# A change to a kernel

A Trainium2 kernel in Tile. Each change is traced through the code before it is run; then its result is given, and at the end why.

## The inputs

From the reference program:

~~~python
D_MODEL = 1024
BATCH = 1
SEQ = 256
DEPTH = 2
GRID_W = 64
CTX_LEN = 256
N_EVEN = (DEPTH + 1) // 2
N_ODD = DEPTH // 2
EPS = 1e-6
A_CH = D_MODEL // 2
CONV_K = 31
B_CH = D_MODEL // 2
B_HEADS = 8
B_HD = B_CH // B_HEADS
CHUNK = 128
IN_E = 2 * A_CH + 2 * B_CH
QK_NOPE = 128
QK_ROPE = 64
V_HD = 128
MLA_HEADS = D_MODEL // V_HD
Q_RANK = 384
KV_RANK = 256
IN_O = Q_RANK + KV_RANK + QK_ROPE
ROPE_AXIS = QK_ROPE // 2
ROPE_FREQS = ROPE_AXIS // 2
ROPE_BASE = 10000.0
Q_BLOCK = 128
ATTN_SCALE = (QK_NOPE + QK_ROPE) ** -0.5
D_FF = 2816
N_EXPERTS = 8
TOP_K = 2
D_EXPERT = 3584
kernel_name = 'hybrid_conv_gmlp_mla_moe_dit'
_drawn_inputs = setup_inputs
def setup_inputs(seed: int = 0) -> dict:
    key = jax.random.key(seed)
    ks = iter(jax.random.split(key, 64))
    def nrm(shape, s=1.0):
        return jax.random.normal(next(ks), shape, jnp.float32) * s
    def gain(shape):
        return 1.0 + nrm(shape, 0.02)
    D = D_MODEL
    return {
        'x': nrm((BATCH, SEQ, D)),
        'c': nrm((BATCH, D)),
        'ctx': nrm((BATCH, CTX_LEN, D)),
        'c_ctx': nrm((D,)),
        'w_ada': nrm((DEPTH, D, 6 * D), 0.5 * D ** -0.5),
        'b_ada': nrm((DEPTH, 6 * D), 0.02),
        'norm_g': gain((DEPTH, 2, D)),
        'e_w_in': nrm((N_EVEN, D, IN_E), D ** -0.5),
        'e_conv_w': nrm((N_EVEN, CONV_K, A_CH), CONV_K ** -0.5),
        'e_conv_b': nrm((N_EVEN, A_CH), 0.02),
        'e_ln_a_g': gain((N_EVEN, A_CH)),
        'e_ln_a_b': nrm((N_EVEN, A_CH), 0.02),
        'e_ln_v_g': gain((N_EVEN, B_CH)),
        'e_ln_v_b': nrm((N_EVEN, B_CH), 0.02),
        'e_w_s': nrm((N_EVEN, B_HEADS, CHUNK, CHUNK), CHUNK ** -0.5),
        'e_b_s': gain((N_EVEN, B_HEADS, CHUNK)),
        'e_w_out': nrm((N_EVEN, A_CH + B_CH, D), (A_CH + B_CH) ** -0.5),
        'e_ffn_w1': nrm((N_EVEN, D, D_FF), D ** -0.5),
        'e_ffn_w3': nrm((N_EVEN, D, D_FF), D ** -0.5),
        'e_ffn_w2': nrm((N_EVEN, D_FF, D), D_FF ** -0.5),
        'o_w_in': nrm((N_ODD, D, IN_O), D ** -0.5),
        'o_g_q': gain((N_ODD, Q_RANK)),
        'o_g_kv': gain((N_ODD, KV_RANK)),
        'o_w_uq': nrm((N_ODD, Q_RANK, MLA_HEADS * (QK_NOPE + QK_ROPE)), Q_RANK ** -0.5),
        'o_w_ukv': nrm((N_ODD, KV_RANK, MLA_HEADS * (QK_NOPE + V_HD)), KV_RANK ** -0.5),
        'o_w_o': nrm((N_ODD, MLA_HEADS * V_HD, D), (MLA_HEADS * V_HD) ** -0.5),
        'o_router': nrm((N_ODD, D, N_EXPERTS), D ** -0.5),
        'o_exp_w1': nrm((N_ODD, N_EXPERTS, D, D_EXPERT), D ** -0.5),
        'o_exp_w3': nrm((N_ODD, N_EXPERTS, D, D_EXPERT), D ** -0.5),
        'o_exp_w2': nrm((N_ODD, N_EXPERTS, D_EXPERT, D), D_EXPERT ** -0.5),
        'final_g': gain((D,)),
    }
def setup_inputs(seed=0):
    import zlib
    import numpy as np
    out = dict(_drawn_inputs(seed))
    spreads = {}
    factors = {'ctx': 2.992,
     'norm_g': 3.029,
     'e_conv_b': 8.0,
     'e_ln_a_g': 22.596,
     'e_ln_a_b': 25.029,
     'e_ln_v_g': 8.0,
     'e_ln_v_b': 8.0,
     'e_b_s': 8.0,
     'o_g_q': 8.0,
     'o_g_kv': 8.0,
     'final_g': 19.71}
    for name, (base, spread) in spreads.items():
        noise = np.random.default_rng([zlib.crc32(name.encode()), seed]).standard_normal(out[name].shape)
        drawn = base * np.exp(spread * noise) if base else spread * noise
        out[name] = __import__('jax').numpy.asarray(drawn.astype(out[name].dtype))
    for name, factor in factors.items():
        out[name] = (out[name] * factor).astype(out[name].dtype)
    return out
~~~

## The kernel

This version passes the check below. Parts that the changes do not touch are left out, as marked.

~~~python
from contextlib import ExitStack
import numpy as np
import concourse.bacc as bacc
import concourse.bass as bass
import concourse.tile as tile
from concourse import mybir
from concourse.bass_utils import run_bass_kernel_spmd
from concourse._compat import with_exitstack
F32 = mybir.dt.float32
F32R = mybir.dt.float32r
I32 = mybir.dt.int32
AF = mybir.ActivationFunctionType
ALU = mybir.AluOpType
AX = mybir.AxisListType
PSUM = bass.MemoryType.PSUM
P = 128
D = 1024
KD = D // P
TX = 256
# ... lines 20 to 26 stand in the diff
FF_CUT = (0, 8, 15, 22)
HEADS = 8
ATTN_SCALE = 192 ** -0.5
N_EXP = 8
# ... lines 31 to 37 stand in the diff
_PRM = {}
_at = 0
for _n, _w in (("cc", 16), ("ng", 64), ("bada", 192), ("cw", 4 * CONV_K), ("cb", 4), ("lag", 4), ("lab", 4),
               ("gq", 3), ("gkv", 2), ("fg", 8), ("rt", 64)):
    _PRM[_n] = (_at, _w)
# ... lines 43 to 46 left out
for _n, _w in (("ident", 128), ("tri", 128), ("iota", 128), ("lt", 64)):
# ... lines 48 to 52 left out
for _n, _w in (("cos", 256), ("sin", 256), ("both", 256), ("fold", 128), ("swap", 128), ("first", 1)):
# ... lines 54 to 56 left out
class Stream:
    def __init__(self, nc, pool, specs, loads_ahead, splits_ahead):
        self.nc, self.pool = nc, pool
        self.specs = specs
        self.loads_ahead, self.splits_ahead = loads_ahead, splits_ahead
        self.raws = {}
        self.order = []
        for s in specs:
            if s[1] not in self.order:
                self.order.append(s[1])
        self.pos = {k: i for i, k in enumerate(self.order)}
        self.last = {}
        for i, s in enumerate(specs):
            self.last[s[1]] = i
        self.src = {s[1]: s[2] for s in specs}
        self.at = {s[0]: i for i, s in enumerate(specs)}
        self.loaded = 0
        self.split = 0
        self.done = {}
        self.extra = None
        self.lent = {}
    def more_room(self, pool, n):
        self.extra, self.n_extra, self.since = pool, n, self.loaded
    def load_to(self, n):
        while self.loaded < min(n, len(self.order)):
            key = self.order[self.loaded]
            src = self.src[key]
            w = src.shape[1]
            pool, bufs = self.pool, ROOMS
            if self.extra and (self.loaded - self.since) % (ROOMS + self.n_extra) < self.n_extra:
                pool, bufs = self.extra, self.n_extra
            raw = pool.tile([P, ROOM], F32, tag="raw", name=f"raw{self.loaded}", bufs=bufs)
            n_dma = 2 if self.loaded in (2, 3) or len(self.order) - self.loaded <= LATE else 1
            for i in range(n_dma):
                c = slice(i * w // n_dma, (i + 1) * w // n_dma)
                self.nc.sync.dma_start(raw[:, c], src[:, c])
            self.raws[key] = raw
            self.loaded += 1
    def split_to(self, n):
        while self.split < min(n, len(self.specs)):
            name, key, _, off, size, exact = self.specs[self.split]
            self.load_to(self.pos[key] + 1)
            raw = self.raws[key][:, off : off + size]
            if exact:
                self.done[name] = raw
            else:
                if name in self.lent:
                    wh, wl = self.lent.pop(name)
                else:
                    wh = self.pool.tile([P, 1024], F32R, tag="wh", name=f"wh{self.split}")
                    wl = self.pool.tile([P, 1024], F32R, tag="wl", name=f"wl{self.split}")
                self.nc.scalar.copy(wh[:, :size], raw)
                self.nc.vector.tensor_sub(wl[:, :size], raw, wh[:, :size].bitcast(F32))
                self.done[name] = (wh, wl)
            if self.last[key] == self.split:
                del self.raws[key]
            self.split += 1
    def get(self, name):
        i = self.at[name]
        self.load_to(self.pos[self.specs[i][1]] + 1 + self.loads_ahead)
        self.split_to(i + 1 + self.splits_ahead)
        return self.done.pop(name)
def weight_order(w):
    specs = []
    def chunk(key, src, parts, exact=False):
        at, n = 0, 0
        while parts:
            piece, size = [], 0
            while parts and size + parts[0][1] <= ROOM:
                piece.append((parts[0][0], size, parts[0][1]))
                size += parts.pop(0)[1]
            for name, off, cols in piece:
                specs.append((name, (key, n), src[:, at : at + size], off, cols, exact))
            at, n = at + size, n + 1
    def ada(l, *cs):
        for c in cs:
            chunk(("ada", l, c), w["ada"][l, c], [(f"ada{l}_{c}_{h}", 2048) for h in range(2)], True)
    ada(0, 0)
    chunk(("win", 0), w["win"][0], [(f"win0{m}", 1024) for m in range(4)])
    ada(0, 1, 2, 3)
    chunk(("win", 1), w["win"][1], [(f"win1{m}", 1024) for m in range(4)])
    ada(0, 4, 5)
# ... lines 139 to 147 stand in the diff
        n = len(specs)
        chunk(("ffn", i), w["f13"][i], [(f"f{h}_{2 * i + f}", 1024) for f in range(2) for h in (1, 3)])
        ffn[2 * i], ffn[2 * i + 1] = specs[n : n + 2], specs[n + 2 : n + 4]
        del specs[n:]
    specs += ffn.pop(0) + ffn.pop(1)
    for t in range(3):
        for f in range(FF_CUT[t], FF_CUT[t + 1]):
            specs += ffn.pop(f, [])
        nk = FF_CUT[t + 1] - FF_CUT[t]
        for g in range(2):
            chunk(("f2", t, g), w[f"f2{t}"][g], [(f"f2_{t}_{4 * g + m}", nk * P) for m in range(4)])
    chunk("owin_kv", w["owkv"], [(f"owkv{m}", 1024) for m in range(3)])
    ada(1, 3, 4, 5)
    chunk("owin_q", w["owq"], [(f"owq{m}", 1024) for m in range(3)])
    ada(1, 6, 7)
    late = []
    for p in range(4):
        chunk(("pair", p), w["opair"][p], [(f"qr{p}", 384), (f"k{p}", 512), (f"qn{p}", 768), (f"v{p}", 512)])
        if p:
            late.append(specs.pop())
            specs += late[p - 2 : p - 1]
            ada(1, 7 + p)
    specs.append(late[2])
    for g in range(2):
        chunk(("wo", g), w["wo"][g], [(f"wo{4 * g + m}", 1024) for m in range(4)])
    ada(1, 11)
    steps = [(e, j) for e in range(N_EXP) for j in range(N_J)]
    def second(e, j):
        chunk(("e2", e, j), w["e2"][e, j], [(f"e2_{e}_{j}_{f}", 1024) for f in range(4)])
    for i, (e, j) in enumerate(steps):
# ... lines 178 to 182 left out
        for h in range(2):
            chunk(("e13", e, j, h), w["e13"][e, j, h], [(f"e13_{e}_{j}_{4 * h + k}", 1024) for k in range(4)])
        if i and not end:
            second(*steps[i - 1])
    specs += held
    second(*steps[-1])
    return specs
@with_exitstack
def trunk(ctx: ExitStack, tc, w, out, taps=None):
# ... lines 192 to 198 stand in the diff
    n_mm = [0]
    def bank(kind="mm"):
        if kind == "mm":
            i = n_mm[0] % 6
            n_mm[0] += 1
            kind = "A" if i < 4 else "B"
        bufs = {"A": 4, "B": 2, "C": 2}[kind]
        return ps.tile([P, 512], F32, tag=kind, bufs=bufs, name=f"bank{kind}")
    def scratch(dtype=F32):
        return tmp.tile([P, T], dtype, tag="tmp", name="scratch")
    def mm3(acc, wh, wl, ah, al, first, last):
        nc.tensor.matmul(acc, wh, ah, start=first, stop=False)
        nc.tensor.matmul(acc, wh, al, start=False, stop=False)
        nc.tensor.matmul(acc, wl, ah, start=False, stop=last)
    def hilo(hi, lo, src):
        nc.scalar.copy(hi, src)
        nc.vector.tensor_sub(lo, src, hi.bitcast(F32))
    def tap(name, ap):
        if name in taps:
            nc.sync.dma_start(taps[name], ap)
    prm = const.tile([P, N_PRM], F32, name="prm")
    nc.sync.dma_start(prm, w["prm"])
    right = ExitStack()
    xp = right.enter_context(tc.tile_pool(name="xp", bufs=1, side="right"))
# ... lines 223 to 229 stand in the diff
    def prm_(n):
        return prm[:, _PRM[n][0] : _PRM[n][0] + _PRM[n][1]]
    def cst_(n):
        return cst[:, _CST[n][0] : _CST[n][0] + _CST[n][1]]
    ident = cst_("ident")
    eps = const.tile([P, 1], F32, name="eps")
    nc.vector.memset(eps, EPS)
    ones = const.tile([P, P], F32, name="ones")
# ... lines 238 to 266 stand in the diff
        return l, c, acc, rows
    def ada_finish(l, c, acc, rows):
        for b in range(4):
            nc.tensor.transpose(acc[:, b * P : (b + 1) * P], rows[:, b * P : (b + 1) * P], ident)
        parts = acc.rearrange("p (b q r) -> p b r q", b=4, q=4)[:, :, :2, :]
        nc.vector.tensor_reduce(out=adaT[:, l, c], in_=parts, axis=AX.X, op=ALU.add)
        nc.vector.tensor_add(adaT[:, l, c], adaT[:, l, c], bada[:, l, c])
        s, c6 = c // 6, c % 6
        if c6 < 4:
            k = slice(2 * c6, 2 * c6 + 2)
            nc.vector.scalar_tensor_tensor(out=gsc[:, l, s, k, :], in0=adaT[:, l, c, 2:4, :], scalar=1.0,
                                           in1=ng[:, l, s, k, :], op0=ALU.add, op1=ALU.mult)
    def ada(l, *chunks):
        last = None
        for c in chunks:
            now = ada_sums(l, c)
            if last:
                ada_finish(*last)
            last = now
        ada_finish(*last)
# ... lines 287 to 289 left out
    class Sum:
        def __init__(self, n):
            self.n, self.acc, self.last = n, None, None
        def square(self, ap):
            if self.acc is None:
                self.acc = small.tile([P, T], F32, tag="sum", name="sum", bufs=2)[:, : self.n]
                nc.scalar.activation(self.acc, ap, AF.Square)
            else:
                if self.last is not None:
                    nc.vector.tensor_add(self.acc, self.acc, self.last)
                self.last = scratch()[:, : self.n]
                nc.scalar.activation(self.last, ap, AF.Square)
        def roots(self, count, then=None):
            nt = self.n // P
            t = bank("C")
            for j, part in enumerate((self.acc, self.last)):
                for i in range(nt):
                    nc.tensor.matmul(t[:, i : i + 1], part[:, i * P : (i + 1) * P], ones[:, 0:1],
                                     start=(i == 0 and j == 0), stop=(i == nt - 1 and j == 1))
            r = small.tile([P, 8], F32, tag="root", name="root")
            nc.scalar.activation(r[:, :nt], t[:, :nt], AF.Sqrt, bias=eps, scale=1.0 / count)
            if then:
                ready_for(then, r)
            nc.vector.reciprocal(r[:, 4 : 4 + nt], r[:, :nt])
            return r[:, 4 : 4 + nt]
        def rstd(self, count, then=None, between=None):
            r = self.roots(count, then)
            if between:
                between()
            out = bank()[:, : self.n]
            for i in range(self.n // P):
                nc.tensor.matmul(out[:, i * P : (i + 1) * P], r[:, i : i + 1].to_broadcast([P, P]), ident,
                                 start=True, stop=True)
            return out
    def outer(names, hi, lo, n_tok=T):
        accs = [bank() for _ in names]
        parts = [ws.get(nm) for nm in names]
        cut = KD - 3
        for k in range(cut):
            for acc, (wh, wl) in zip(accs, parts):
                mm3(acc[:, :n_tok], wh[:, k * P : (k + 1) * P], wl[:, k * P : (k + 1) * P], hi(k), lo(k), k == 0, False)
        for m, (acc, (wh, wl)) in enumerate(zip(accs, parts)):
            for k in range(cut, KD):
                mm3(acc[:, :n_tok], wh[:, k * P : (k + 1) * P], wl[:, k * P : (k + 1) * P], hi(k), lo(k), False, k == KD - 1)
            yield m, acc
    def one(name, hi, lo, n_tok, nk=KD):
        acc = bank()
        wh, wl = ws.get(name)
        for k in range(nk):
# ... lines 339 to 350 stand in the diff
            nc.vector.scalar_tensor_tensor(out=lo[:, c], in0=n[:, c], scalar=shift(l, s, k, r), in1=hi[:, c].bitcast(F32),
                                           op0=ALU.add, op1=ALU.subtract)
    def residual(k, acc, s):
        for r in range(2):
# ... lines 355 to 367 stand in the diff
        return [hq.tile([P, 4, T], F32R, tag="hq", name="hq") for _ in range(4)]
    def operand():
        h = quads()
        return (lambda k: h[k // 4][:, k % 4, :]), (lambda k: h[2 + k // 4][:, k % 4, :])
# ... lines 372 to 377 stand in the diff
        tap_l = mix.tile([P, CONV_K], F32R, name="tap_l")
        half = CONV_K // 2
        nc.gpsimd.memset(pad[:, :, :, :half], 0.0)
        nc.gpsimd.memset(pad[:, :, :, half + TX :], 0.0)
        cv = mix.tile([P, 4, T], F32, name="cv")
        u = mix.tile([P, 4, T], F32, name="u")
        cw = prm_("cw").rearrange("p (m j) -> p m j", m=4)
        hilo(tap_h, tap_l, cw[:, 3, :])
        mean_w = mix.tile([P, P], F32, name="mean_w")
        nc.gpsimd.memset(mean_w, 1.0 / 512)
        taps_left = []
        def pair(ap):
            return ap.rearrange("p (r t) -> p r t", r=2)
        def tap_step(m, j):
            o, i = pair(cv[:, m, :]), pad[:, m, :, j : j + TX]
            if j == (PE_TAPS if m == 3 else 0):
                nc.vector.tensor_scalar(out=o, in0=i, scalar1=cw[:, m, j : j + 1], scalar2=prm_("cb")[:, m : m + 1],
                                        op0=ALU.mult, op1=ALU.add)
            else:
                nc.vector.scalar_tensor_tensor(out=o, in0=i, scalar=cw[:, m, j : j + 1], in1=o,
                                               op0=ALU.mult, op1=ALU.add)
        def glu(m, val, gate):
            sg = scratch()
            nc.scalar.activation(sg, gate, AF.Sigmoid)
            nc.vector.tensor_mul(pad[:, m, :, half : half + TX], pair(val), pair(sg))
# ... lines 403 to 420 stand in the diff
        got = {}
        accs = [bank() for _ in range(4)]
        parts = []
# ... lines 424 to 443 stand in the diff
            got[m] = one(f"win1{m}", hi, lo, T)
            if m == 0:
                nc.sync.dma_start(ws_t, w["ws"])
                nc.sync.dma_start(bc, w["bc"])
                nc.sync.dma_start(cst[:, P:], w["cst"][:, P:])
            if m % 2:
                glu(2 + m // 2, got[m - 1], got[m])
            fill(6)
        ada(0, 4, 5)
        vacc = [bank() for _ in range(4)]
        for q in range(4):
            wh, wl = ws.get(f"winv{q}")
            for kk in range(2):
                k = 2 * q + kk
                c = slice(kk * 512, (kk + 1) * 512)
                for t in range(4):
                    tk = slice(t * P, (t + 1) * P)
                    nc.tensor.matmul(vacc[t], hi(k)[:, tk], wh[:, c], start=(k == 0), stop=False)
# ... lines 462 to 491 stand in the diff
            for t in range(4):
                for hd in (2 * m, 2 * m + 1):
                    o = 64 * (hd % 2)
                    nc.tensor.matmul(sacc[o : o + 64, t * P : (t + 1) * P], vs[t][:, hd * 64 : (hd + 1) * 64],
                                     ws_t[:, hd, :], start=True, stop=True, tile_position=(0, o))
            s = scratch()
            bb = bc[:, 2, m * P : (m + 1) * P].unsqueeze(1).to_broadcast([P, 4, P])
# ... lines 499 to 512 stand in the diff
                nc.vector.tensor_add(cv[:, 3, :], cv[:, 3, :], acc3)
            nc.tensor.matmul(mean, mean_w, cv[:, m, :], start=(m == 0), stop=(m == 3))
        var = Sum(T)
# ... lines 516 to 541 stand in the diff
    hi, lo = operand()
    modulated(0, rstd, 0, 1, hi(0), lo(0))
    ada_finish(*due[0])
    due.append(ada_sums(1, 2))
    modulated(1, rstd, 0, 1, hi(1), lo(1))
    ada_finish(*due[1])
    for k in range(2, KD):
        modulated(k, rstd, 0, 1, hi(k), lo(k))
    ada_finish(*due[2])
    with tc.tile_pool(name="ffn", bufs=1, side="right", reuse_waits="tile") as fp:
        gh = fp.tile([P, 8, T], F32R, name="gh")
        gl = fp.tile([P, 8, T], F32R, name="gl")
        def act(i, a1, a3):
            s = scratch()
            nc.scalar.activation(s, a1, AF.Silu)
            g = scratch()
            nc.vector.tensor_mul(g, s, a3)
            hilo(gh[:, i, :], gl[:, i, :], g)
            return s
        st = Sum(T)
        for t in range(3):
            f0, f1 = FF_CUT[t], FF_CUT[t + 1]
            f = f0
            if t == 0:
                got = []
                for m, acc in outer(["f1_0", "f3_0", "f1_1", "f3_1"], hi, lo):
                    got.append(acc)
# ... lines 569 to 583 left out
    due = [ada_sums(1, 3)]
    rstd = st.rstd(D, None, lambda: due.append(ada_sums(1, 4, "mm")))
    hi, lo = operand()
# ... lines 587 to 596 left out
    lp = right.enter_context(tc.tile_pool(name="lp", bufs=1, side="right", reuse_waits="tile"))
# ... lines 598 to 607 left out
    with tc.tile_pool(name="latent", bufs=1, side="left", reuse_waits="tile") as lt:
# ... lines 609 to 611 left out
        for m, acc in outer([f"owkv{m}" for m in range(3)], hi, lo):
# ... lines 613 to 634 left out
        due = [ada_sums(1, 6)]
# ... lines 636 to 644 left out
    op = left.enter_context(tc.tile_pool(name="heads", bufs=1, side="left", reuse_waits="tile"))
    att = ExitStack()
    late = att.enter_context(tc.tile_pool(name="late", bufs=2, side="left", reuse_waits="tile"))
    ap = att.enter_context(tc.tile_pool(name="att", bufs=2, side="left", reuse_waits="tile"))
    o_h = op.tile([P, HEADS, TX], F32R, name="o_h")
    o_l = op.tile([P, HEADS, TX], F32R, name="o_l")
    def project(p):
        wh, wl = ws.get(f"qr{p}")
        turn = bank()
# ... lines 654 to 658 left out
        wh, wl = ws.get(f"k{p}")
# ... lines 660 to 676 left out
        wh, wl = ws.get(f"qn{p}")
        acc = bank()
# ... lines 679 to 712 left out
    def values(p):
        wh, wl = ws.get(f"v{p}")
# ... lines 715 to 729 left out
    def attend(p, probs, v_h, v_l):
        for b in range(2):
            pt_h = late.tile([P, 4, TX], F32R, tag="pt_h", name="pt_h")
            pt_l = late.tile([P, 4, TX], F32R, tag="pt_l", name="pt_l")
            for qt in range(2):
                tp = bank("C")
                for t in range(4):
                    nc.tensor.transpose(tp[:, t * P : (t + 1) * P], probs[2 * b + qt][:, t * P : (t + 1) * P], ident)
                c = slice(qt * P, (qt + 1) * P)
                hilo(pt_h[:, :, c], pt_l[:, :, c], tp.rearrange("p (t q) -> p t q", t=4))
            if b == 0 and p < 3:
                extra = ada_sums(1, 8 + p, "mm")
            acc = bank()[:, :TX]
            hd = slice(b * P, (b + 1) * P)
            for t in range(4):
                mm3(acc, v_h[:, t, hd], v_l[:, t, hd], pt_h[:, t, :], pt_l[:, t, :], t == 0, t == 3)
            hilo(o_h[:, 2 * p + b, :], o_l[:, 2 * p + b, :], acc)
        if p < 3:
            ada_finish(*extra)
# ... lines 749 to 755 left out
        if p:
            v = values(p)
        o = attend(p, probs, *v)
    att.close()
    right.close()
    more = right.enter_context(tc.tile_pool(name="more", bufs=1, side="right", reuse_waits="tile"))
    ws.more_room(more, MORE)
    def third():
        return more.tile([P, 2, D], F32R, tag="xe", name="xe", bufs=1)
    early = third()
    ws.lent["e13_0_0_3"] = early[:, 0, :], early[:, 1, :]
    rt = prm_("rt").rearrange("p (k e) -> p k e", k=KD)
    route = ExitStack()
    rp = route.enter_context(tc.tile_pool(name="route", bufs=1, side="right", reuse_waits="tile"))
    acc = bank("C")
    for k in range(KD):
        nc.tensor.matmul(acc[:N_EXP, :1], rt[:, k, :], shift(1, 1, k, 0), start=(k == 0), stop=(k == KD - 1))
    col = rp.tile([N_EXP, 1], F32, name="col")
    nc.vector.tensor_copy(col, acc[:N_EXP, :1])
    nc.tensor.matmul(acc[:, :N_EXP], col.to_broadcast([N_EXP, P]), ident[:N_EXP, :N_EXP], start=True, stop=True)
# ... lines 776 to 780 left out
    raw_lg = bank("C")
    st = Sum(TX)
    ready_for(AF.Sqrt, o)
    def logits(k):
        for t in range(2):
            nc.tensor.matmul(raw_lg[:, t * 8 : t * 8 + 8], x1[:, k, t * P : (t + 1) * P], rtg[:, k, :],
                             start=(k == 0 and t == 0), stop=(k == KD - 1 and t == 1))
    for m in range(KD):
        acc = one(f"wo{m}", lambda k: o_h[:, k, :], lambda k: o_l[:, k, :], TX)
        if m == KD - 1:
            ws.split_to(ws.at["e13_0_0_3"] + 1)
        nc.vector.scalar_tensor_tensor(out=x1[:, m, :], in0=acc[:, :TX], scalar=gated(1, 0, m, 0),
                                       in1=x1[:, m, :], op0=ALU.mult, op1=ALU.add)
        st.square(x1[:, m, :])
        nc.scalar.activation(xg[:, m, :], x1[:, m, :], AF.Copy, scale=gain(1, 1, m, 0))
        if 0 < m <= 7:
            logits(m - 1)
    tap("att", x1)
    left.close()
    mo = left.enter_context(tc.tile_pool(name="moe", bufs=1, side="left", reuse_waits="tile"))
    tok_h = mo.tile([P, 2, D], F32R, name="tok_h")
    tok_l = mo.tile([P, 2, D], F32R, name="tok_l")
# ... lines 803 to 808 left out
    turned_x = [[bank() for _ in range(2)] for _ in range(2)]
    def turn_x(k):
        for t in range(2):
            nc.tensor.transpose(turned_x[t][k // 4][:, k % 4 * P : (k % 4 + 1) * P], xg[:, k, t * P : (t + 1) * P], ident)
    in_order = ExitStack()
    in_order.enter_context(tc.manual_schedule(engines={mybir.EngineType.PE, mybir.EngineType.Activation, mybir.EngineType.DVE}))
    for k in range(0, 4):
        turn_x(k)
    r = st.roots(D)
    for k in range(7, 8):
        logits(k)
    for t in range(2):
        nc.vector.scalar_tensor_tensor(out=lg[:, t, :], in0=raw_lg[:, t * 8 : t * 8 + 8], scalar=r[:, t : t + 1], in1=base,
                                       op0=ALU.mult, op1=ALU.add)
# ... lines 823 to 863 left out
            r = small.tile([P, 8], F32, tag="root", name="root")
# ... lines 865 to 883 left out
        acc = bank("C")
# ... lines 885 to 894 left out
    with tc.tile_pool(name="exp", bufs=2, side="right", reuse_waits="tile") as ep:
# ... lines 896 to 899 left out
            return ep.tile([P, 2, D], F32R, tag="xe", name="xe", bufs=2) if n_slots[0] % 3 else third()
        def hots(p):
            G = ep.tile([P, 2, 2, CAP], F32R, tag="G", name="G", bufs=1)
# ... lines 903 to 906 left out
        def gather(p):
            xe = [slots().rearrange("p h (k s) -> p h k s", k=KD) for _ in range(2)]
# ... lines 909 to 920 left out
        def spread(p):
            G, tp = Gs.pop(p), bank("C")
# ... lines 923 to 939 left out
        ws.splits_ahead = 3
# ... lines 941 to 960 left out
        def up(e, j):
            xe = xes[e]
            a1, a3 = ps.tile([P, 512], F32, tag="A", bufs=4, name="a1"), ps.tile([P, 512], F32, tag="A", bufs=4, name="a3")
            for k in range(KD):
                wh, wl = ws.get(f"e13_{e}_{j}_{k}")
# ... lines 966 to 978 left out
        def turn(g, last=False):
            tp = bank("C")
# ... lines 981 to 990 left out
        def down(e, j, t_h, t_l, fs=range(4)):
            if j == 0:
                ys[e] = [ps.tile([P, 512], F32, tag="B", bufs=2, name="yb") for _ in range(2)]
            yb = ys[e]
            for f in fs:
                wh, wl = ws.get(f"e2_{e}_{j}_{f}")
                first, last = j == 0 and f == 0, j == N_J - 1 and f == 3
# ... lines 998 to 1081 left out
        def overflow():
            G = ep.tile([P, 2, 2, CAP], F32R, tag="G", name="G", bufs=1)[:, 0].bitcast(F32)
# ... lines 1084 to 1086 left out
            xe, y = room[:, 0, :].rearrange("p (k s) -> p k s", k=KD), room[:, 1, :]
            def places(e, first):
                tp = bank("C")
# ... lines 1090 to 1098 left out
            for e in range(N_EXP):
# ... lines 1100 to 1112 left out
                for j in range(N_J):
                    a1, a3 = bank("A"), bank("A")
                    for k in range(KD):
                        if k % 2 == 0:
                            raw = wp.tile([P, ROOM], F32, tag="raw", name="raw", bufs=ROOMS)
# ... lines 1118 to 1125 left out
                    tp = bank("C")
# ... lines 1127 to 1129 left out
                    for f in range(4):
                        if f % 2 == 0:
                            raw = wp.tile([P, ROOM], F32, tag="raw", name="raw", bufs=ROOMS)
# ... lines 1133 to 1180 left out
def _tiles(wt, cols):
    wt = wt[:, cols] if cols is not None else wt
# ... lines 1183 to 1187 left out
def layouts(x, c, ctx, c_ctx, w_ada, b_ada, norm_g, e_w_in, e_conv_w, e_conv_b, e_ln_a_g, e_ln_a_b, e_ln_v_g, e_ln_v_b,
# ... lines 1189 to 1221 left out
    for t in range(3):
        wt = e_ffn_w2[0][FF_CUT[t] * P : FF_CUT[t + 1] * P]
# ... lines 1224 to 1257 left out
~~~

## The check

Each version is built for the chip and then run in the instruction-level simulator with its race detector on. The run must end, and the outputs must be finite and agree with the reference within bounds. A version can fail by a data race, a semaphore race, a deadlock, NaN or inf, wrong values, a read of memory that it has not written, or a refusal by the build. The simulator fills memory that was never written with NaN and refuses most reads of bytes that still belong to an earlier tile. Tile gives a tile its slot at its first write; tiles of one tag take their slots in the order in which the code first writes them, while other ready work may be reordered; a deadlock over slots is found when the kernel is built.

## Change 1, to the kernel above

~~~diff
--- before.py
+++ after.py
@@ -20,7 +20,7 @@
 T = 512
 EPS = 1e-6
 CONV_K = 31
-PE_TAPS = 16
+PE_TAPS = 14
 PADW = TX + CONV_K - 1
 GRID_W = 64
 N_FF = 22
@@ -31,7 +31,7 @@
 LATE = 8
 ROOM = 2048
 ROOMS = 8
-MORE = 5
+MORE = 6
 D_EXP = 3584
 N_J = D_EXP // 512
 CAP = P
@@ -139,9 +139,10 @@
     chunk("winv", w["win"][2], [(f"winv{q}", 1024) for q in range(4)])
     ada(0, 6, 7)
     chunk("winu", w["win"][3], [(f"winu{m}", 1024) for m in range(4)])
-    ada(0, 8, 9, 10, 11)
     for h in range(2):
         chunk(("wout", h), w["wout"][h], [(f"wout{h}{q}", 1024) for q in range(4)])
+        if h == 0:
+            ada(0, 8, 9, 10, 11)
     ada(1, 0, 1, 2)
     ffn = {}
     for i in range(N_FF // 2):
@@ -192,7 +193,7 @@
     nc = tc.nc
     taps = taps or {}
     const = ctx.enter_context(tc.tile_pool(name="const", bufs=1))
-    wp = ctx.enter_context(tc.tile_pool(name="wp", bufs=4))
+    wp = ctx.enter_context(tc.tile_pool(name="wp", bufs=3))
     ps = ctx.enter_context(tc.tile_pool(name="ps", bufs=1, space=PSUM))
     tmp = ctx.enter_context(tc.tile_pool(name="tmp", bufs=6))
     small = ctx.enter_context(tc.tile_pool(name="small", bufs=2))
@@ -223,7 +224,7 @@
     xT = xp.tile([P, KD, T], F32, name="xT")
     cst = const.tile([P, N_CST], F32, name="cst")
     nc.sync.dma_start(cst[:, :P], w["cst"][:, :P])
-    ws = Stream(nc, wp, weight_order(w), 7, 1)
+    ws = Stream(nc, wp, weight_order(w), 7, 0)
     for i in range(4):
         nc.sync.dma_start(xT[:, 2 * i : 2 * i + 2, :], w["x"][:, 2 * i : 2 * i + 2, :])
     ws.load_to(8)
@@ -238,29 +239,31 @@
     nc.vector.memset(ones, 1.0)
     cs = const.tile([P, KD, 32], F32, name="cs")
     nc.vector.memset(cs, 0.0)
+    idle = const.tile([P, 1], F32, name="idle")
+    def ready_for(func, after):
+        nc.scalar.activation(idle, after[:, 0:1], func, bias=eps, scale=0.0)
+    ready_for(AF.Silu, eps)
     nc.scalar.activation(cs[:, :, :2], prm_("cc").rearrange("p (k m) -> p k m", k=KD), AF.Silu)
     adaT = const.tile([P, 2, 12, 4, 2], F32, name="adaT")
     gsc = const.tile([P, 2, 2, KD, 2], F32, name="gsc")
     ng = prm_("ng").rearrange("p (l s k r) -> p l s k r", l=2, s=2, k=KD)
     bada = prm_("bada").rearrange("p (l c b r) -> p l c b r", l=2, c=12, b=4)
-    idle = const.tile([P, 1], F32, name="idle")
     def shift(l, s, k, r):
         return adaT[:, l, 6 * s + k // 2, k % 2, r : r + 1]
     def gain(l, s, k, r):
         return gsc[:, l, s, k, r : r + 1]
     def gated(l, s, k, r):
         return adaT[:, l, 6 * s + 4 + k // 4, k % 4, r : r + 1]
-    def ready_for(func, after):
-        nc.scalar.activation(idle, after[:, 0:1], func, bias=eps, scale=0.0)
     def ada_sums(l, c, kind="C", rows=True):
-        wt = [ws.get(f"ada{l}_{c}_{h}").rearrange("p (k n) -> p k n", k=4) for h in range(2)]
         acc = bank(kind)
-        for i in range(2):
-            for q in range(4):
-                k = 2 * q + i
-                nc.tensor.matmul(acc[32 * q : 32 * q + 32, :], cs[:, k, :], wt[k // 4][:, k % 4, :],
-                                 start=(i == 0), stop=(i == 1), tile_position=(0, 32 * q))
+        for h in range(2):
+            ada_half(l, c, h, acc)
         return ada_rows(l, c, acc) if rows else (l, c, acc)
+    def ada_half(l, c, h, acc):
+        wt = ws.get(f"ada{l}_{c}_{h}").rearrange("p (k n) -> p k n", k=4)
+        for q in range(4):
+            nc.tensor.matmul(acc[32 * q : 32 * q + 32, :], cs[:, 4 * h + q, :], wt[:, q, :],
+                             start=(h == 0), stop=(h == 1), tile_position=(0, 32 * q))
     def ada_rows(l, c, acc):
         rows = scratch()
         nc.scalar.copy(rows, acc)
@@ -339,12 +342,16 @@
             mm3(acc[:, :n_tok], wh[:, k * P : (k + 1) * P], wl[:, k * P : (k + 1) * P], hi(k), lo(k), k == 0, k == nk - 1)
         return acc
     x1 = const.tile([P, KD, TX], F32, name="x1")
-    def modulated(k, rstd, l, s, hi, lo):
+    def modulated(k, rstd, l, s, hi, lo, between=None):
         n = scratch()
         for r in range(2):
             c = slice(r * TX, (r + 1) * TX)
             nc.vector.scalar_tensor_tensor(out=n[:, c], in0=xT[:, k, c], scalar=gain(l, s, k, r), in1=rstd[:, c],
                                            op0=ALU.mult, op1=ALU.mult)
+        if between:
+            between()
+        for r in range(2):
+            c = slice(r * TX, (r + 1) * TX)
             nc.scalar.activation(hi[:, c], n[:, c], AF.Identity, bias=shift(l, s, k, r))
         for r in range(2):
             c = slice(r * TX, (r + 1) * TX)
@@ -355,13 +362,25 @@
             c = slice(r * TX, (r + 1) * TX)
             nc.vector.scalar_tensor_tensor(out=xT[:, k, c], in0=acc[:, c], scalar=gated(0, s, k, r),
                                            in1=xT[:, k, c], op0=ALU.mult, op1=ALU.add)
+    start = ExitStack()
+    start.enter_context(tc.manual_schedule(engines={mybir.EngineType.PE, mybir.EngineType.Activation, mybir.EngineType.DVE}))
+    ready_for(AF.Sqrt, cs[:, 0, :])
+    def warm(n, by=ones):
+        for _ in range(n):
+            nc.tensor.matmul(bank("B")[:, : by.shape[1]], ones, by, start=True, stop=True)
+    warm(13)
     st = Sum(T)
     for k in range(KD):
         st.square(xT[:, k, :])
-    for k in range(KD):
-        nc.tensor.matmul(bank("C"), ones, xT[:, k, :], start=True, stop=True)
-    rstd = st.rstd(D)
-    ada(0, 0)
+        if k in (0, 1, 4, 5, 6):
+            warm(1, xT[:, k, :])
+    acc = bank("C")
+    rstd = st.rstd(D, None, lambda: ada_half(0, 0, 0, acc))
+    warm(1, xT[:, 0, :])
+    ada_half(0, 0, 1, acc)
+    warm(2)
+    ada_finish(*ada_rows(0, 0, acc))
+    warm(1, xT[:, 0, :])
     left = ExitStack()
     hq = left.enter_context(tc.tile_pool(name="hq", bufs=4, side="left", reuse_waits="tile"))
     def quads():
@@ -372,6 +391,8 @@
     hi, lo = operand()
     with tc.tile_pool(name="mix", bufs=1, side="right", reuse_waits="tile") as mix:
         ws_t = mix.tile([P, 8, P], F32, name="ws_t")
+        pad_h = mix.tile([P, 2, PADW], F32R, name="pad_h")
+        pad_l = mix.tile([P, 2, PADW], F32R, name="pad_l")
         bc = mix.tile([P, 3, 512], F32, name="bc")
         pad = mix.tile([P, 4, 2, PADW], F32, name="pad")
         tap_h = mix.tile([P, CONV_K], F32R, name="tap_h")
@@ -403,18 +424,17 @@
             taps_left.extend([lambda j=j: tap_step(m, j) for j in range(PE_TAPS if m == 3 else 0, CONV_K)])
         def conv_products():
             acc = bank()
-            pad_h = mix.tile([P, 2, PADW], F32R, tag="v", name="pad_h", bufs=4)
-            pad_l = mix.tile([P, 2, PADW], F32R, tag="v", name="pad_l", bufs=4)
-            hilo(pad_h, pad_l, pad[:, 3])
             for j in range(PE_TAPS):
                 if j % 2 == 0:
-                    d = mix.tile([P, 2, 2, P], F32R, tag="v", name="d", bufs=4)
-                for i, tp in enumerate((tap_h, tap_l)):
-                    nc.scalar.activation(d[:, j % 2, i, :], ident, AF.Copy, scale=tp[:, j : j + 1].bitcast(F32))
-                mm3(pair(acc), d[:, j % 2, 0, :], d[:, j % 2, 1, :], pad_h[:, :, j : j + TX], pad_l[:, :, j : j + TX],
+                    d = scratch(F32R)
+                    for i in range(4):
+                        if j + i // 2 < PE_TAPS:
+                            tap = (tap_h, tap_l)[i % 2][:, j + i // 2 : j + i // 2 + 1]
+                            nc.scalar.activation(d[:, i * P : (i + 1) * P], ident, AF.Copy, scale=tap.bitcast(F32))
+                c = j % 2 * 2 * P
+                mm3(pair(acc), d[:, c : c + P], d[:, c + P : c + 2 * P], pad_h[:, :, j : j + TX], pad_l[:, :, j : j + TX],
                     j == 0, j == PE_TAPS - 1)
-                fill(1)
-            return acc
+                yield acc
         def fill(n):
             run(taps_left[:n])
             del taps_left[:n]
@@ -424,20 +444,50 @@
         def first(m, k):
             wh, wl = parts[m]
             mm3(accs[m], wh[:, k * P : (k + 1) * P], wl[:, k * P : (k + 1) * P], hi(k), lo(k), k == 0, k == KD - 1)
-        for k in range(KD):
-            if k % 2 == 0:
-                if k:
-                    ada(0, k // 2)
+        lend = u.rearrange("p m t -> p (m t)").bitcast(F32R)
+        ws.lent["win10"] = lend[:, :1024], lend[:, 1024:]
+        for k in range(2):
+            modulated(k, rstd, 0, 0, hi(k), lo(k), lambda: ws.split_to(ws.split + 1))
+            parts.append(ws.get(f"win0{k}"))
+        ws.split_to(ws.split + 2)
+        parts += [ws.get(f"win0{m}") for m in (2, 3)]
+        for m, k in ((0, 0), (1, 0), (0, 1), (1, 1)):
+            first(m, k)
+            warm(2)
+        acc = bank("C")
+        ada_half(0, 1, 0, acc)
+        ada_half(0, 1, 1, acc)
+        adas = ada_rows(0, 1, acc)
+        for k in range(2):
+            first(2, k)
+        ada_finish(*adas)
+        for k in range(2):
+            first(3, k)
+        warm(1, xT[:, 0, :])
+        order = (0, 2, 1, 3)
+        for c in range(1, 4):
+            for k in (2 * c, 2 * c + 1):
                 modulated(k, rstd, 0, 0, hi(k), lo(k))
-                if k == 0:
-                    parts += [ws.get(f"win0{m}") for m in range(4)]
-                modulated(k + 1, rstd, 0, 0, hi(k + 1), lo(k + 1))
-            if 0 < k < 6:
-                for m in range(4):
-                    first(m, k - 1)
-        for m in (0, 2, 1, 3):
-            for k in range(5, KD):
-                first(m, k)
+            if c < 3:
+                acc = bank("C")
+                ada_half(0, c + 1, 0, acc)
+                for m in order[:2]:
+                    first(m, 2 * c)
+                ada_half(0, c + 1, 1, acc)
+                adas = ada_rows(0, c + 1, acc)
+                for m in order[2:]:
+                    first(m, 2 * c)
+                ada_finish(*adas)
+                for m in order:
+                    first(m, 2 * c + 1)
+        ready_for(AF.Sigmoid, hi(KD - 1).bitcast(F32))
+        ws.split_to(ws.split + 1)
+        for pair_ in ((0, 2), (1, 3)):
+            for k in (KD - 2, KD - 1):
+                for m in pair_:
+                    first(m, k)
+        start.close()
+        ws.splits_ahead = 1
         for m in range(2):
             glu(m, accs[m], accs[2 + m])
         for m in range(4):
@@ -462,30 +512,34 @@
                     nc.tensor.matmul(vacc[t], hi(k)[:, tk], wl[:, c], start=False, stop=False)
                     nc.tensor.matmul(vacc[t], lo(k)[:, tk], wh[:, c], start=False, stop=(k == KD - 1))
             fill(6)
+        ws.splits_ahead = 2
         ada(0, 6, 7)
-        vs, stats = [], small.tile([P, 4, 2], F32, tag="vstat", name="vstat", bufs=1)
+        hilo(pad_h, pad_l, pad[:, 3])
+        vs, stats = [], small.tile([P, 4, 4], F32, tag="vstat", name="vstat", bufs=1)
+        total, off, dev, root = (stats[:, i, :] for i in range(4))
         for t in range(4):
             v = mix.tile([P, T], F32, tag="v", name="v", bufs=4)
-            nc.scalar.activation(v, vacc[t], AF.Gelu_apprx_tanh)
-            bn = small.tile([P, 6], F32, tag="bn", name="bn")
-            nc.vector.bn_stats(bn, v)
-            nc.vector.bn_aggr(stats[:, t, :], bn)
+            nc.scalar.activation(v, vacc[t], AF.Gelu_apprx_tanh, accum_out=total[:, t : t + 1])
             vs.append(v)
             fill(2)
-        vr = small.tile([P, 4], F32, tag="vr", name="vr", bufs=1)
-        nc.scalar.activation(vr, stats[:, :, 1], AF.Sqrt, bias=eps)
-        nc.vector.reciprocal(vr, vr)
+        nc.vector.tensor_scalar_mul(off, total, -1.0 / 512)
+        for t in range(4):
+            nc.scalar.activation(scratch(), vs[t], AF.Square, bias=off[:, t : t + 1], accum_out=dev[:, t : t + 1])
+        nc.scalar.activation(root, dev, AF.Sqrt, bias=eps, scale=1.0 / 512)
+        nc.vector.reciprocal(root, root)
+        nc.vector.tensor_mul(off, off, root)
         for t in range(4):
             v = vs[t]
-            nc.vector.tensor_scalar(out=v, in0=v, scalar1=stats[:, t, 0:1], scalar2=vr[:, t : t + 1],
-                                    op0=ALU.subtract, op1=ALU.mult)
+            nc.scalar.activation(v, v, AF.Identity, bias=off[:, t : t + 1], scale=root[:, t : t + 1])
             nc.gpsimd.tensor_mul(v, v, bc[:, 0, :])
             nc.gpsimd.tensor_add(v, v, bc[:, 1, :])
             fill(2)
+        late = ExitStack()
+        late.enter_context(tc.manual_schedule(engines={mybir.EngineType.PE, mybir.EngineType.Activation, mybir.EngineType.DVE}))
         for m in range(4):
             uacc = one(f"winu{m}", hi, lo, T)
+            fill((9, 5, 4, 0)[m])
             nc.scalar.activation(u[:, m, :], uacc, AF.Gelu_apprx_tanh)
-            fill(6)
         y = quads()
         for m in range(4):
             sacc = bank()
@@ -499,14 +553,31 @@
             nc.vector.tensor_add(s.rearrange("p (c i) -> p c i", c=4), sacc.rearrange("p (c i) -> p c i", c=4), bb)
             nc.gpsimd.tensor_mul(u[:, m, :], u[:, m, :], s)
             fill(2)
-        acc3 = conv_products()
-        for m in range(4):
-            hilo(y[0][:, m, :], y[2][:, m, :], u[:, m, :])
+        for j, acc3 in enumerate(conv_products()):
+            fill(1 if j < 6 else 0)
+            if j in (2, 5, 8, 11):
+                m = (2, 5, 8, 11).index(j)
+                hilo(y[0][:, m, :], y[2][:, m, :], u[:, m, :])
+        ready_for(AF.Sqrt, u[:, 3, :])
+        st = Sum(T)
+        def mix_out(h):
+            for q in range(4):
+                wh, wl = ws.get(f"wout{h}{q}")
+                for m in (2 * q, 2 * q + 1):
+                    acc = bank()
+                    for k in range(4):
+                        c = slice((m % 2 * 4 + k) * P, (m % 2 * 4 + k + 1) * P)
+                        mm3(acc, wh[:, c], wl[:, c], y[h][:, k, :], y[2 + h][:, k, :], k == 0, k == 3)
+                    yield m
+                    residual(m, acc, 0)
+                    if h:
+                        st.square(xT[:, m, :])
+        mean = bank("C")
+        first_half = mix_out(0)
+        for m in first_half:
             fill(2)
-        ada(0, 8, 9, 10, 11)
-        fill(8)
-        ready_for(AF.Sqrt, u[:, 3, :])
-        mean = bank("C")
+            if m == 5:
+                break
         for m in range(4):
             if m == 3:
                 fill(len(taps_left))
@@ -516,26 +587,32 @@
         for m in range(4):
             nc.vector.tensor_sub(cv[:, m, :], cv[:, m, :], mean)
             var.square(cv[:, m, :])
-        ra = var.rstd(512, AF.Silu)
-        for m in range(4):
-            n = scratch()
+        for m in first_half:
+            pass
+        due = []
+        ra = var.rstd(512, AF.Silu, lambda: due.append(ada_sums(0, 8)))
+        due.append(ada_sums(0, 9, "mm", False))
+        ns = [scratch() for _ in range(4)]
+        for m, n in enumerate(ns):
             nc.vector.tensor_mul(n, cv[:, m, :], ra)
-            a = scratch()
-            nc.scalar.activation(a, n, AF.Silu, bias=prm_("lab")[:, m : m + 1], scale=prm_("lag")[:, m : m + 1])
+        for m, a in enumerate(ns):
+            nc.scalar.activation(a, a, AF.Silu, bias=prm_("lab")[:, m : m + 1], scale=prm_("lag")[:, m : m + 1])
             hilo(y[1][:, m, :], y[3][:, m, :], a)
-        st = Sum(T)
+            if m == 0:
+                ada_finish(*due[0])
+            elif m == 1:
+                due[1] = ada_rows(*due[1])
+                due.append(ada_sums(0, 10))
+                ada_finish(*due[1])
+            elif m == 2:
+                due.append(ada_sums(0, 11, "mm"))
         ready_for(AF.Sqrt, a)
-        for h in range(2):
-            for q in range(4):
-                wh, wl = ws.get(f"wout{h}{q}")
-                for m in (2 * q, 2 * q + 1):
-                    acc = bank()
-                    for k in range(4):
-                        c = slice((m % 2 * 4 + k) * P, (m % 2 * 4 + k + 1) * P)
-                        mm3(acc, wh[:, c], wl[:, c], y[h][:, k, :], y[2 + h][:, k, :], k == 0, k == 3)
-                    residual(m, acc, 0)
-                    if h:
-                        st.square(xT[:, m, :])
+        for d in due[2:]:
+            ada_finish(*d)
+        ws.splits_ahead = 1
+        late.close()
+        for m in mix_out(1):
+            pass
     tap("mix", xT)
     due = [ada_sums(1, 0)]
     rstd = st.rstd(D, AF.Silu, lambda: due.append(ada_sums(1, 1, "mm")))
~~~

### Trace

1. Hunks in order.
 - `PE_TAPS` 16 to 14: number of conv taps on PE for m=3.
 - `MORE` 5 to 6: one more `raw` slot of 8 KiB in pool `more`.
 - `weight_order`: `ada(0, 8, 9, 10, 11)` moves between `wout0*` and `wout1*`.
 - `wp` `bufs` 4 to 3: tags `wh` and `wl`, which take the pool's default; `raw` has its own `bufs=ROOMS`.
 - `Stream(..., 7, 0)`: `splits_ahead` from 1 to 0.
 - `idle`, `ready_for` move up; a Silu preload is added; `ada_half` replaces the inner loop of `ada_sums`.
 - `modulated` gets `between` and splits its loop.
 - The `start` region fixes the order of PE, Activation and DVE; `warm` writes tag B banks.
 - `mix`: own `pad_h`, `pad_l`; `d` now comes from `scratch(F32R)`; `conv_products` becomes a generator.
 - `win0` phase rewritten; `u` lent to `win10`; `start.close()` after it.
 - Layer-norm statistics by `accum_out`; the `late` region; `mix_out` generator; ada 8 to 11 interleaved.

2. `ada_half` arithmetic. Before, quadrant q summed k = 2q and 2q+1. Now it sums k = q (h=0) and k = 4+q (h=1). `wt[:, q, :]` of half h is k = 4h+q, matching `cs[:, 4 * h + q, :]`. `ada_finish` adds all four quadrants, so the total over eight k is unchanged. `start=(h == 0)` clears one quadrant of one bank each, and the Trainium skill's PSUM page makes the zero region bank by quadrant, so quadrants do not disturb each other. Between the halves other matmuls go to other banks. Sound.

3. `ready_for(AF.Silu, eps)`: `eps` is written by `nc.vector.memset(eps, EPS)` above it, and `idle` is allocated before the call. Later `ready_for(AF.Sqrt, cs[:, 0, :])` reads `cs` after memset and Silu. Every byte is written.

4. PSUM tags in `start`. `rstd` takes the first "mm" bank (i=0, tag A). `accs` take i=1..4: A, A, A, B. That is four A live and one B. `warm` takes the other B slot in turn and its tile has no reader. `acc = bank("C")` for ada 0 plus `roots`' C bank fill both C slots; the root is read by the Sqrt before it is needed again. No PSUM shortage appears.

5. Stream position, with `splits_ahead` 0. Specs 0 and 1 are `ada0_0_0`, `ada0_0_1` (exact, no split tile). `ada_half(0, 0, 1, acc)` leaves `ws.split` = 2. Specs 2 to 5 are `win00` to `win03`; then six exact halves for ada 1, 2, 3; then `win10`.

6. Loop k=0: `modulated(0, ..., lambda: ws.split_to(ws.split + 1))` splits spec 2: `wh` tile 1, `wl` tile 1. `ws.get("win00")` splits nothing more. k=1: `win01`, tile 2. Then `ws.split_to(ws.split + 2)` splits `win02` (tile 3) and `win03` (tile 4). Only `win10` is in `ws.lent`; `name in self.lent` is false for all four of these. So `win03` asks for a fourth `wh` and `wl` from `self.pool.tile([P, 1024], F32R, tag="wh", ...)`, which has no `bufs`, hence three slots.

7. Does any of the three earlier tiles end in time? Tile 4 gets its slot at its first write, `self.nc.scalar.copy(wh[:, :size], raw)`, on Activation. Slots must be freed by tile 1, 2 or 3. Tile 1 (`win00`) is read by `first(0, k)` for k = 0 to 7, the last in the `pair_` loop: `first(0, 7)`. `win01` ends at `first(1, 7)` and `win02` at `first(2, 7)`, also there. All three live until the end of the phase.

8. What does `first(0, 7)` need? `hi(7)` and `lo(7)`, from `modulated(7, ...)` in the c=3 trip. Its `nc.scalar.activation(hi[:, c], n[:, c], AF.Identity, ...)` is on Activation, after the copy of `win03` in program order. `start` is still open, since `start.close()` comes after the `pair_` loop, and it names Activation, PE and DVE. So Activation cannot pass the stuck copy to reach `hi(2)`, still less `hi(7)`.

9. The cycle: copy of `win03` waits for a `wh` slot; the slot waits for `first(0, 7)` (or 1, 7 or 2, 7); that waits for `hi(7)`; `hi(7)` waits in Activation order behind the copy. PE closes a second one: `first(3, 0)` stands before `first(0, 7)` in PE's order and needs the stuck tile. `wl` forms a third on DVE through `tensor_sub`.

10. Could the previous text have held only three? No: it got all four `win0{m}` too, with `bufs=4`, one slot for each; at those gets the one split ahead was exact `ada0_1_0`. Could the slots be enlarged elsewhere? `Stream` is printed whole, and `wp` is passed to it as is. Lines 287 to 289 are left out, but `u` did not exist there, and the printed `win0` phase lends nothing for `win03`.

11. Space, in case the build refuses first. `wp` loses 2 tiles of 4096 B. `mix` gains two of 2 * 286 * 4 = 2288 B, 4576 B in all, under the 8192 B freed. `more` gains 8192 B, which balances exactly. No growth beyond the passing version.

12. Remaining places. `residual(m, acc, 0)` in `mix_out(0)` reads chunks 4 and 5, finished by `ada(0, 4, 5)`. The get order `wout0*`, ada 8, 9, 10, 11, `wout1*` matches the new specs. Conv: `tap_step` starts m=3 at j=14 and PE takes 0 to 13, so 31 taps are covered; `pad_h` is written by `hilo` before use, after both `glu` calls. Bias `off` = -mean, then times `root`: (v - mean) * root, correct. `hi, lo` lent through `u`: `u[:, m]` is first written at winu, after `win10`'s readers.

13. `outer(["f1_0", "f3_0", "f1_1", "f3_1"])` also holds four splits, outside a printed fixed-order region; reordering may save it, but it comes later.

14. Weighing: the four-tiles-in-three-slots cycle is independent of schedule, since the region fixes the order of all three engines. It is met while the build assigns slots, before any value can be compared. The forecast is a deadlock found at build, at the first write of `win03`'s `wh`.

Verdict before the run: it deadlocks (chance of passing: 4 in 100).

### Result

The version deadlocked.

~~~text
DeadlockException: Deadlock detected!
Tile wh5_275 (needed by I-277, InstTensorCopy from kernel.py::108) is waiting for a slot of tag 'wh' of pool 'wp' (bufs=3); all of that tag's slots are held by wh2_250, wh3_263, wh4_271.
Tile raw13_360 (needed by I-361, InstDMACopy from kernel.py::92) is waiting for a slot of tag 'raw' of pool 'wp' (bufs=8); all of that tag's slots are held by raw10_279, raw11_310, raw12_316, raw3_89, raw6_96, raw7_98, raw8_197, raw9_258.
If the tiles on a line above must be live at the same time, raise bufs= for their tag or give some of them another tag.
  line 1330, in kernel: with tile.TileContext(nc, schedule_with_timeline_sim=False) as tc:
~~~

## Trying a fix

Steps 6 to 9 found it: `wh5_275` is the split of `win03`, and `wh2_250`, `wh3_263`, `wh4_271` are `win00` to `win02`. The `raw` line follows, as `raw3_89` feeds that copy. The idle `cv` can hold `win03`, keeping `bufs=3`.

~~~diff
--- before.py
+++ after.py
@@ -447,4 +447,6 @@
         lend = u.rearrange("p m t -> p (m t)").bitcast(F32R)
         ws.lent["win10"] = lend[:, :1024], lend[:, 1024:]
+        lend = cv.rearrange("p m t -> p (m t)").bitcast(F32R)
+        ws.lent["win03"] = lend[:, :1024], lend[:, 1024:]
         for k in range(2):
             modulated(k, rstd, 0, 0, hi(k), lo(k), lambda: ws.split_to(ws.split + 1))
~~~

`cv` has 2048 words per partition, exactly both halves of `win03`. Its first own write is in `tap_step`, traced after `first(3, 7)`, so that write waits for the matmuls and closes no cycle. No space is added. Later `winu` and `wout` splits need at most three slots before earlier readers free one. The risk is a second fault in `late`, or in the four-name `outer`, which needs reordering. Chance of passing: 80 in 100.

The patched version was refused by the build.

~~~text
DOES NOT COMPILE: [INTERNAL_ERROR] [NCC_INLA001] Unhandled exception with message: === BIR verification failed ===
Reason: Instruction output is consumed by FP32r matmult I-335 but is not rounded to FP32r
Instruction: I-545
Opcode: TensorScalarPtr
Instruction Source: (TensorScalarPtr: I-545)Source Kernel "kernel:"File "kernel.py",line 415
Output index: 0
Argument AP:
Access Pattern: [[2048,128],[1,512]]
Offset: 0
Memory Location: {cv_237}@SB<0,187872>(128x8192)#Internal DebugInfo: <cv_237||[128, 4, 512]>
[cut]
~~~

### A second try, on top of the first

The slot deadlock is no longer reported; the first patch fell short in how it lent the place. The build now names I-545, a `TensorScalarPtr` writing 512 elements at offset 0 of `cv_237`, and the FP32r matmul I-335. That write fits `tap_step` for m = 0: its output is F32, while `win03` made matmuls read the same tile through `bitcast(F32R)`. The check refuses it although the write is traced after those matmuls. The message is cut after the memory location. The change itself lends `u` to `win10` the same way, and `u` also takes F32 writes, so it is likely open to the same refusal. Each loan needs its own F32R tile that shares only the slot: one tag, one buffer, loan written first. The old `pad_h` and `v` shared tag `v` across these dtypes and passed.

~~~diff
--- before.py
+++ after.py
@@ -401,6 +401,8 @@
         nc.gpsimd.memset(pad[:, :, :, :half], 0.0)
         nc.gpsimd.memset(pad[:, :, :, half + TX :], 0.0)
-        cv = mix.tile([P, 4, T], F32, name="cv")
-        u = mix.tile([P, 4, T], F32, name="u")
+        lend_c = mix.tile([P, 2, D], F32R, tag="cv", name="lend_c", bufs=1)
+        lend_u = mix.tile([P, 2, D], F32R, tag="u", name="lend_u", bufs=1)
+        cv = mix.tile([P, 4, T], F32, tag="cv", name="cv", bufs=1)
+        u = mix.tile([P, 4, T], F32, tag="u", name="u", bufs=1)
         cw = prm_("cw").rearrange("p (m j) -> p m j", m=4)
         hilo(tap_h, tap_l, cw[:, 3, :])
@@ -445,8 +447,6 @@
             wh, wl = parts[m]
             mm3(accs[m], wh[:, k * P : (k + 1) * P], wl[:, k * P : (k + 1) * P], hi(k), lo(k), k == 0, k == KD - 1)
-        lend = u.rearrange("p m t -> p (m t)").bitcast(F32R)
-        ws.lent["win10"] = lend[:, :1024], lend[:, 1024:]
-        lend = cv.rearrange("p m t -> p (m t)").bitcast(F32R)
-        ws.lent["win03"] = lend[:, :1024], lend[:, 1024:]
+        ws.lent["win10"] = lend_u[:, 0, :], lend_u[:, 1, :]
+        ws.lent["win03"] = lend_c[:, 0, :], lend_c[:, 1, :]
         for k in range(2):
             modulated(k, rstd, 0, 0, hi(k), lo(k), lambda: ws.split_to(ws.split + 1))
~~~

Matmuls now read `lend_c` and `lend_u`, written only by the F32R split, while `cv` and `u` stay F32. Both tiles of a tag take 8192 bytes, so space is unchanged. `cv` waits for `first(3, 7)` and `u` for the `win10` matmuls; both precede them in the code, so no cycle forms. Remaining risk: a later fault in `late` or in the four-name `outer`, never reached under the simulator so far. Chance of passing: 82 in 100.

The patched version passed the check.

The run confirms that `bufs=3` is enough once `win03` has its own place, though the patched version was not run on a chip. The patch cures the fault. It adds one wait: the first write of `cv` waits for the last reader of `win03`, the `first(3, 7)` matmuls. That `u` as first lent to `win10` would have been refused is not proven, since no run tested that hunk alone.

## Why change 1 failed

Two printed rules decide the case: a tile takes its slot at its first write, and `start` fixes the order of Activation, PE and DVE. Before the change `wp` had `bufs=4`, one slot for each `win0{m}`, and the phase stood in no printed fixed-order region.

The first patch brought a second fault of its own. By the build's message, an output that an FP32r matmul consumes has to be rounded to FP32r. The run indicates that the test goes by the tile and not by the order: `cv` was refused for a write traced after the matmuls that read `win03` in it. Two tiles of one tag with one buffer use the same bytes, yet each keeps its own dtype and writers, and the slot orders the second tile's first write behind the first tile's last use.

On a chip. The build stops while the instructions are being ordered, so no program exists and nothing reaches a chip.

The trace in hindsight. The forecast was right, by the real cause. Steps 6 to 9 decided it.

Step 12 is false in "`hi, lo` lent through `u`": `ws.lent["win10"]` lends `u` as the `wh` and `wl` of `win10`; `hi` and `lo` come from `operand()`. Its conclusion about the first write of `u` stands for the order of accesses, but does not settle whether the build takes an F32 tile read as F32R.

Step 13's doubt about `outer` is settled: the patched version keeps `bufs=3` and passed, so its four names did not deadlock there. Step 10 touched left-out lines without resting on them.

To carry over. When a change lowers a pool's default `bufs`, count for each tag without its own `bufs` how many tiles are taken before the first one's last reader. Inside a `manual_schedule` region, check whether that reader, or work it depends on, stands behind the waiting write, or behind work that needs it, in an engine's fixed order. When an FP32r matmul is to read lent bytes that also take plain F32 writes, share the slot between two tiles and not one tile through `bitcast`.
